# A change to a kernel

A Trainium2 kernel in raw Bass. Each change is traced through the code before it is run; then its result is given, and at the end why.

## The inputs

From the reference program:

~~~python
D_MODEL = 1024
BATCH = 1
SEQ = 512
DEPTH = 2
RMS_EPS = 1e-6
ROPE_THETA = 500000.0
HEAD_DIM = 64
ROPE_DIMS = HEAD_DIM // 4
Q_BLOCK = 128
NEG_INF = -1e30
MLSTM_HEADS = 4
MLSTM_HEAD_DIM = D_MODEL // 2 // MLSTM_HEADS
MLSTM_W = MLSTM_HEADS * MLSTM_HEAD_DIM
MLSTM_CHUNK = 64
CONV_WIDTH = 4
DIFF_HEADS = 4
DIFF_HEAD_DIM = D_MODEL // 2 // DIFF_HEADS // 2
DIFF_W = DIFF_HEADS * 2 * DIFF_HEAD_DIM
NSA_HEADS = D_MODEL // HEAD_DIM
NSA_KV_HEADS = 4
NSA_HEAD_DIM = HEAD_DIM
NSA_Q_W = NSA_HEADS * NSA_HEAD_DIM
NSA_KV_W = NSA_KV_HEADS * NSA_HEAD_DIM
CMP_BLOCK = 32
CMP_STRIDE = 16
CMP_HIDDEN = 256
SEL_BLOCK = 64
N_SEL = 6
N_LOCAL = 2
WINDOW = 256
NSA_Q_BLOCK = 32
FORCE_SCORE = 1e4
FFN_HIDDEN = -(-8 * D_MODEL // (3 * 256)) * 256
EVEN_SPLITS = (2 * MLSTM_W, MLSTM_W, MLSTM_W, MLSTM_HEADS, MLSTM_HEADS, DIFF_W, DIFF_W, DIFF_W)
ODD_SPLITS = (NSA_Q_W,) + (NSA_KV_W,) * 6 + (3 * NSA_HEADS,)
kernel_name = "hybrid_mlstm_diffattn_nsa_swiglu"
~~~

The reference program's inputs, by name, type and shape:

~~~text
x: float32 [1, 512, 1024]
l0_mix_norm: float32 [1024]
l0_w_in: float32 [1024, 3592]
l0_conv_w: float32 [4, 1024]
l0_b_igate: float32 [4]
l0_b_fgate: float32 [4]
l0_mlstm_norm: float32 [4, 128]
l0_lam_q1: float32 [64]
l0_lam_k1: float32 [64]
l0_lam_q2: float32 [64]
l0_lam_k2: float32 [64]
l0_diff_norm: float32 [4, 128]
l0_w_out: float32 [1024, 1024]
l0_ffn_norm: float32 [1024]
l0_w_gate: float32 [1024, 2816]
l0_w_up: float32 [1024, 2816]
l0_w_down: float32 [2816, 1024]
l1_mix_norm: float32 [1024]
l1_w_in: float32 [1024, 2608]
l1_cmp_pos_k: float32 [32, 64]
l1_cmp_w1_k: float32 [2048, 256]
l1_cmp_w2_k: float32 [256, 64]
l1_cmp_pos_v: float32 [32, 64]
l1_cmp_w1_v: float32 [2048, 256]
l1_cmp_w2_v: float32 [256, 64]
l1_b_gate: float32 [16, 3]
l1_w_out: float32 [1024, 1024]
l1_ffn_norm: float32 [1024]
l1_w_gate: float32 [1024, 2816]
l1_w_up: float32 [1024, 2816]
l1_w_down: float32 [2816, 1024]
final_norm: float32 [1024]
~~~

## The kernel

This version passes the check below. Parts that the changes do not touch are left out, as marked.

~~~python
from contextlib import ExitStack
import concourse.bass as bass
from concourse import mybir
ALU = mybir.AluOpType
ACT = mybir.ActivationFunctionType
AX = mybir.AxisListType
F32 = mybir.dt.float32
F32R = mybir.dt.float32r
P = 128
D = 1024
T = 512
KT = D // P
# ... lines 13 to 31 left out
K_IDENT, K_ONES, K_ROPEC, K_ROPES, K_CAUSAL, K_WIN = 0, 128, 256, 768, 1280, 1792
K_CADD, K_VIS, K_TRI, K_SEL, K_KLT, K_SA, K_SB, K_HALF, K_END = 2176, 2304, 2336, 2464, 2976, 3040, 3048, 3056, 3088
def shape_constants():
# ... lines 35 to 48 left out
    c[:, K_CAUSAL + T - P:K_CAUSAL + T] = np.where(col[None, :] <= r[:, None], 0.0, -BIG)
# ... lines 50 to 60 left out
    c[:, K_KLT:K_KLT + 64] = (np.arange(8)[None, :] < np.arange(8)[:, None]).reshape(1, 64)
# ... lines 62 to 77 left out
             + run("WO1", 8) + run("UP1", 2 * HT) + run("DN1", 16))
UNITS = len(UNIT_LIST)
AT = {unit: u for u, unit in enumerate(UNIT_LIST)}
FIRST = {name: AT[name, 0] for name, _ in UNIT_LIST}
HALVED = [u + 1 for u, (name, _) in enumerate(UNIT_LIST) if name in ("C1K", "C1V") and UNIT_LIST[u + 1][0] != "VSW"]
WIDTH = {"IF": KT * 8, "GT": KT * 48, "DN0": UNIT, "DN1": UNIT}
def stage_of(u):
    return UNIT_LIST[u]
def loads_of(u):
    return 2 if stage_of(u)[0] == "VSW" else 1
def loads_in_slot(u):
    return sum(loads_of(v) for v in range(u % RAW, u + 1, RAW))
TILES = ([("X", b) for b in range(8)] + [("PAR", 0)]
         + [("VD", i) for i in range(4)] + [("IF", 0)] + [("VM", i) for i in range(4)]
         + [unit for unit in L0_UNITS if unit[0] in ("QD", "KD", "QK", "O")]
         + [("WO0", m) for m in range(8)] + [("UP0", t) for t in range(2 * HT)] + [("DN0", m) for m in range(8)]
         + [("KC", 0), ("KC", 1), ("VC", 0), ("VC", 1), ("KS", 0), ("KS", 1), ("KW", 0), ("KW", 1)]
         + [("Q", m) for m in range(5)] + [("KCD", 0), ("Q", 5), ("Q", 6), ("Q", 7), ("GT", 0)]
         + [("VSW", i) for i in range(4)]
         + [("OC", k) for k in range(8)] + [(kind, k) for k in range(16) for kind in ("OB", "OT")]
         + [("WO1", m) for m in range(8)] + [("UP1", t) for t in range(2 * HT)] + [("DN1", m) for m in range(8)])
SLOTS = 20
SLOT0 = AT["QD", 0]
DECAY_AT = (9, 15, 19, 23)
def block_at(i):
    return i * (i + 1) // 2 * P
def plan_banks():
    bank, used, nxt, turn = {}, [0] * 8, 0, 0
    for kind, k in TILES:
        if kind in ("DN0", "DN1"):
            b, nxt = k % 2, 2
        elif kind in ("UP0", "UP1"):
            b, nxt = k % ABANKS, 0
        elif kind == "IF":
            b = 6
        elif (kind, k) == ("QD", 0):
            b = 7
        elif kind in ("QD", "KD", "QK", "O"):
            b, turn = turn, 1 - turn
        elif kind == "OC":
            b = k % 2
        elif kind in ("OB", "OT"):
            b = int(kind == "OT")
        elif kind == "WO0":
            b = (1, 0, 2, 3)[k % 4]
        else:
            b, nxt = nxt % ABANKS, nxt + 1
        bank[kind, k] = (b, used[b])
        used[b] += 1
    return bank
BANK = plan_banks()
SWAP = [i + 8 if i < 8 else i - 8 if i < 16 else i for i in range(32)]
SET_ORDER = [(3, 1), (2, 1), (2, 0), (3, 0), (1, 1), (1, 0), (0, 1), (0, 0)]
NSETS = TT * 2 * HEADS
DUP_AT = [("KS", 1), ("KW", 0), ("KW", 1), ("Q", 0)]
CMP_FIRST = {("VC", 1): 0, ("KS", 0): 1, ("KS", 1): 4, ("KW", 0): 7, ("KW", 1): 10, ("Q", 0): 13, ("Q", 1): 16,
             ("Q", 2): 19, ("Q", 3): 22, ("Q", 4): 25, ("Q", 5): 28, ("Q", 6): 30}
def cmp_entries(unit):
    if unit not in CMP_FIRST:
        return range(0)
    return range(CMP_FIRST[unit], min([e for e in CMP_FIRST.values() if e > CMP_FIRST[unit]] + [2 * CHUNKS]))
def set_of(n):
    batch = n // 8
    return *SET_ORDER[batch // 2], 8 * (batch % 2) + n % 8
def set_tiles(i, win):
    return min(i + 1, 3) if win else i + 1
def set_keys(i, win):
    return slice((i + 1 - set_tiles(i, win)) * P, (i + 1) * P)
def values_at(b):
    return 8 * b + 12
def sums_turned_at(b):
    i, win, _ = set_of(8 * b)
    return values_at(b) + 2 * set_tiles(i, win)
ROWS_AT = (130, 130, 132, 134)
def rows_at(n):
    return [q for q, at in enumerate(ROWS_AT) if at == n]
def batches_at(at, n):
    return [b for b in range(NSETS // 8) if at(b) == n]
TAKES = []
for _n in range(0, NSETS, 2):
    TAKES += [(_n, 2)] if set_tiles(*set_of(_n)[0:2]) <= 2 else [(_n, 1), (_n + 1, 1)]
TAKE_OF = {first + k: t for t, (first, count) in enumerate(TAKES) for k in range(count)}
def on_act(t):
    return t % 3 == 0
def taken_before(t):
    return sum(on_act(k) == on_act(t) for k in range(t + 1))
def turn_bank(n):
    return 2 + (n // 2 if TAKES[TAKE_OF[n]][1] == 2 else n) % 2
def turn_column(n):
    return n % 2 * set_tiles(*set_of(n)[0:2]) * P if TAKES[TAKE_OF[n]][1] == 2 else 0
def taken_first(n):
    return [max(TAKE_OF[m] for m in range(n) if turn_bank(m) == turn_bank(n) and TAKE_OF[m] < TAKE_OF[n])] if n >= 2 else []
def gain_at(n, m, it=0):
    c = GAIN[n] + m
    return slice(c, c + 1) if isinstance(it, int) else bass.ds(it * 2 + c, 1)
def tile_at(m, it=0, step=2):
    return slice(m * T, (m + 1) * T) if isinstance(it, int) else bass.ds(it * (step * T) + m * T, T)
def trunk(nc, A, consts, out):
    with ExitStack() as ctx:
        at = [(nc.sbuf_base + 31) // 32 * 32]
        def place(name, width, dt=F32, offset=None):
            o = at[0] if offset is None else offset
            if offset is None:
                at[0] += (4 * width + 31) // 32 * 32
            return nc.alloc_sbuf_tensor_at(name, [P, width], dt, offset=o)[:, :]
        sems = {}
        def S(name):
            if name not in sems:
                sems[name] = ctx.enter_context(nc.semaphore(name))
            return sems[name]
        kc = place("shape_constants", K_END)
        par = place("feature_params", PROWS)
        hT = place("residual", KT * T)
        y_at = at[0]
        yh = place("y_high", KT * T, F32R)
        yl = place("y_low", KT * T, F32R)
        rinv = place("rinv", T)
        raw = [place(f"raw{s}", UNIT) for s in range(RAW)]
        wh = [place(f"w_high{s}", UNIT, F32R) for s in range(SPL)]
        wl = [place(f"w_low{s}", UNIT, F32R) for s in range(SPL)]
        tmp = [place(f"work{s}", 516) for s in range(4)]
        rcol = place("rcol", 4)
        msq = place("msq", 4)
        ssx = place("ssx", 4)
        bif = place("bias_if", 2)
        bgate = place("bias_gate", 48)
        lams = place("lam_sums", 2)
        lame = place("lam_exps", 2)
        neglam = place("neg_lambda", 4)
        w2k = place("w2k", 256)
        w2v = place("w2v", 128)
        ucol = place("u_col", 16)
        densq = place("den_sq", 4)
        em2col = place("exp_neg2m_col", 16)
        hss = place("head_sumsq", 32)
        hrc = place("head_rms", 32)
        gates = place("gates", 192)
        nmx = place("neg_max", 16)
        rsum = place("row_sum", 16)
        coef = place("coef", 16)
        kcd = place("kc_dup", 128)
        hid = place("cmp_hidden", 256)
        neghalf = place("neg_half", 32)
        arena = (at[0] + 127) // 128 * 128
        assert arena + 4 * 2 * HT * T <= nc.sbuf_usable_end, (arena + 4 * 2 * HT * T, nc.sbuf_usable_end)
        def row(name, first, rows, dt=F32):
            return place(name, rows * T, dt, arena + 4 * first * T)
        qk = row("qk_m", 0, 8)
        vm = place("v_m", 4 * VMW, F32, arena + 4 * 8 * T)
        so = row("sig_o", 13, 4)
        qd = row("q_d", 17, 4)
        kd = row("k_d", 21, 4)
        vd = row("v_d", 25, 4)
        sn = [row(f"step{s}", 29 + s, 1) for s in range(8)]
        decay = [row("decay0", 13, 3), row("decay1", 29, 3), row("decay2", 25, 4)]
        nmb = row("neg_m_rows", 37, 4)
        pT = [row(f"diff_probs_T{s}", 41 + s, 1) for s in range(2)]
        osb = [place(f"head_rows{s}", P, F32, arena + 4 * (43 * T + s * P)) for s in range(2)]
        osq = place("head_squares", P, F32, arena + 4 * (43 * T + 2 * P))
        mixh = [row("mix_high_m", 4, 4, F32R), row("mix_high_d", 21, 4, F32R)]
        mixl = [row("mix_low_m", 0, 4, F32R), row("mix_low_d", 17, 4, F32R)]
        xnat = row("x_rows", 29, 8)
        grow = row("gate_rows", 29, 8)
        prow = row("param_rows", 37, 1)
        lamv = row("lam_vectors", 38, 1)
        xsq = row("x_squares", 39, 2)
        ipre, fpre = row("i_pre", 41, 1)[0:4, :], row("f_pre", 42, 1)[0:4, :]
# ... lines 245 to 248 left out
        selm = row("sel_mask", 0, 4)
        tk = row("topk_work", 4, 2)
# ... lines 251 to 270 left out
        ident = kc[:, K_IDENT:K_IDENT + P]
        ones = kc[:, K_ONES:K_ONES + P]
        ropec, ropes = kc[:, K_ROPEC:K_ROPEC + T], kc[:, K_ROPES:K_ROPES + T]
# ... lines 274 to 285 left out
        def v_dst(name, i):
            if name == "VD":
                return vd[:, tcol(i)].rearrange("p (h n) -> p h n", n=P)
# ... lines 289 to 302 left out
        def tcol(m):
            return slice(m * T, (m + 1) * T)
# ... lines 305 to 361 left out
        def take_probs(eng, t):
            n, count = TAKES[t]
# ... lines 364 to 378 left out
        def _(sp):
            sp.dma_start(kc[:, 0:256], consts[:, 0:256]).then_inc(S("ident_in"), 16)
# ... lines 381 to 421 left out
            sp.dma_start(kc[:, 256:K_END], consts[:, 256:K_END]).then_inc(S("consts_in"), 16)
# ... lines 423 to 434 left out
        def _(pe):
# ... lines 436 to 441 left out
            def feature_unit(u, tile, y_ready=None, it=0, per=0, uses=0, mid=None, source=None):
# ... lines 443 to 446 left out
                for k in range(KT):
                    if y_ready:
                        pe.wait_ge(S(y_ready[0]), y_ready[1] + k)
                    mm = mm3(ps(tile)[:, :], wh[s][:, col(k)], wl[s][:, col(k)], high[:, tcol(k)], low[:, tcol(k)],
# ... lines 451 to 456 left out
            def token_unit(u, tiles, j, fresh=False, behind=None):
                s = u % SPL
                unit_split(u)
                for i, tile in enumerate(tiles):
                    if j == 0:
                        wait_bank(pe, tile)
                    for kk in range(2):
# ... lines 464 to 467 left out
                        mm = mm3(ps(tile)[:, :], yh[:, y], yl[:, y], wh[s][:, tcol(kk)], wl[s][:, tcol(kk)],
# ... lines 469 to 475 left out
            def gate_spread(i):
# ... lines 477 to 485 left out
                else:
                    pe.matmul(aux[:, i, :], kc[0:4, K_SEL + (i - 1) * P:K_SEL + i * P],
                              grow[0:4, 6 * T:7 * T], start=True, stop=True).then_inc(S("negM_rows"), 1)
            def narrow_unit(u, tile, n):
# ... lines 490 to 492 left out
                for k in range(KT):
                    mm = mm3(ps(tile)[0:n, :], wh[s][:, k * n:(k + 1) * n], wl[s][:, k * n:(k + 1) * n],
                             yh[:, tcol(k)], yl[:, tcol(k)], k == 0, k == KT - 1)
# ... lines 496 to 518 left out
            for w in range(10):
                pe.matmul(aux[:, 0, 0:256], ident, kc[:, 0:256], start=True, stop=True)
# ... lines 521 to 529 left out
            pe.matmul(aux[:, 0, :], kc[0:4, K_SEL + 3 * P:K_SEL + 4 * P],
# ... lines 531 to 608 left out
            def mixed_product(c, k, first, last):
                u, r = FIRST["WO0"] + c, tcol(k % 4)
# ... lines 611 to 637 left out
            def ffn(layer):
# ... lines 639 to 650 left out
                def down_unit(c, it):
# ... lines 652 to 656 left out
                    for k in range(HALF):
                        g = tcol(half * HALF + k)
# ... lines 659 to 915 left out
        def _(act):
# ... lines 917 to 964 left out
            def post(u):
                name, j = stage_of(u)
                if name in ("VM", "VD") and j == 3:
# ... lines 968 to 971 left out
                    if name == "VM":
                        act.wait_ge(S("negM_rows"), 4)
                        act.activation(nmb[:, tcol(3)], aux[:, 0, :], ACT.Copy).then_inc(S("negM_taken"), 1)
# ... lines 975 to 984 left out
                elif name == "VM" and j == 2:
                    act.wait_ge(S("u_col"), 1)
                    act.activation(em2col, aux[:, 0, 16:32], ACT.Exp, scale=2.0).then_inc(S("exp_negm"), 1)
                    for h in range(3):
                        act.wait_ge(S("negM_rows"), h + 1)
                        act.activation(nmb[:, tcol(h)], aux[:, 1 + h, :], ACT.Copy).then_inc(S("negM_taken"), 1)
# ... lines 991 to 1020 left out
                elif name == "VSW":
                    if j == 0:
                        act.wait_ge(S("hidden_turned"), 2)
                        act.wait_ge(S("v_hidden_zero"), 2)
                        for hc in range(2):
                            turned = aux[:, 3, hc * P:hc * P + CCOLS].rearrange("p (g n) -> p g n", n=NCMP)
                            act.activation(vhid[hc].rearrange("p (g h n) -> p g h n", h=4, n=CPAD)[:, :, :, 0:NCMP],
                                           turned.unsqueeze(2).to_broadcast([P, GROUPS, 4, NCMP]), ACT.Copy)\
# ... lines 1029 to 1032 left out
                    if j == 3:
                        for i in (0, 2):
                            act.wait_ge(S("rows_done"), i + 1)
                            taken_scaled(vsw[:, tcol(i)], (name, i), i)
# ... lines 1037 to 1039 left out
            def duplicate_keys(k):
# ... lines 1041 to 1043 left out
                for g in range(2):
                    for half in range(2):
                        o = act.activation(dst[64 * half:64 * half + 64, tcol(2 * (k % 2) + g)],
# ... lines 1047 to 1156 left out
            def silu(q):
                m = q // 2 + 4 * (q % 2)
                act.wait_ge(S("conv"), 3 * (q + 1))
                act.activation(qk[:, tcol(m)], tmp[2 + q % 2][:, 0:T], ACT.Silu).then_inc(S("qk_done"), 1)
            for s in range(SLOTS):
# ... lines 1162 to 1177 left out
                if name == "O":
                    wait_taken(act, (name, j))
                    act.activation(so[:, tcol(j)], so[:, tcol(j)], ACT.Sigmoid).then_inc(S("sig_o"), 1)
# ... lines 1181 to 1207 left out
            for n in range(0, sums_turned_at(NSETS // 8 - 1) + 2, 2):
# ... lines 1209 to 1222 left out
                for t, (first, _count) in enumerate(TAKES):
# ... lines 1224 to 1249 left out
        def _(dve):
# ... lines 1251 to 1256 left out
            def mean_square(n):
# ... lines 1258 to 1263 left out
                dve.tensor_scalar(msq, src, 1.0 / D, EPS, ALU.mult, ALU.add).then_inc(S("msq"), 1)
            def norm_diag(n):
                dve.wait_ge(S("rcol"), n + 1)
                dve.tensor_tensor(tmp[3][:, 0:T].rearrange("p (i t) -> p i t", t=P),
                                  ident.unsqueeze(1).to_broadcast([P, TT, P]),
                                  rcol.unsqueeze(2).to_broadcast([P, TT, P]), ALU.mult).then_inc(S("norm_diag"), 1)
# ... lines 1270 to 1298 left out
            def lam_sums():
                for k in range(2):
                    a = lamv[:, 128 * k:128 * k + 64]
                    dve.tensor_tensor_reduce(a, a, lamv[:, 128 * k + 64:128 * k + 128], 1.0, 0.0, ALU.mult, ALU.add,
                                             lams[:, k:k + 1]).then_inc(S("lam_sums"), 1)
            def lam_full():
                dve.wait_ge(S("lam_exps"), 1)
                dve.tensor_scalar(neglam[:, 0:1], lame[:, 1:2], lame[:, 0:1], -LAM_INIT, ALU.subtract, ALU.add)\
# ... lines 1307 to 1309 left out
            def rope_steps(r, src, dst, entries):
# ... lines 1311 to 1321 left out
                dve.tensor_tensor(dst, a, b, ALU.add).then_inc(s, 1)
                for e in entries[2:]:
                    cmp_low(e)
            def post(u):
# ... lines 1326 to 1329 left out
                elif name == "IF":
# ... lines 1331 to 1336 left out
                    dve.tensor_scalar(fpre, fpre, bif[0:4, 1:2], None, ALU.add).then_inc(S("f_pre"), 1)
# ... lines 1338 to 1346 left out
                elif name == "VSW":
                    if j == 0:
                        dve.wait_ge(S("gates_turned"), 1)
                        dve.tensor_tensor(gates.rearrange("p (i n) -> p i n", n=48),
                                          aux[:, 2, 0:192].rearrange("p (i n) -> p i n", n=48),
                                          bgate.unsqueeze(1).to_broadcast([P, TT, 48]), ALU.add)\
# ... lines 1353 to 1376 left out
                elif name == "Q":
                    wait_unit(dve, u)
                    r = 12 + j
                    take(qraw[:, tcol(j)], ("Q", j)).then_inc(bank_free(("Q", j)), 1)
# ... lines 1381 to 1384 left out
                    rope_steps(r, qraw[:, tcol(j)], qrot[:, tcol(j)], cmp_entries((name, j)))
# ... lines 1386 to 1415 left out
                elif name in ("WO0", "WO1"):
                    wait_unit(dve, u)
                    dve.tensor_tensor(hT[:, tcol(j)], ps((name, j))[:, :], hT[:, tcol(j)], ALU.add)\
# ... lines 1419 to 1422 left out
            def token_take(u, dst):
                name, _ = stage_of(u)
                dve.wait_ge(S("rows_done"), 2)
                for i in (1, 3):
                    if i == 3:
                        wait_unit(dve, u)
                    dve.tensor_scalar(dst[:, tcol(i)], ps((name, i))[:, :], rcol[:, i:i + 1], None, ALU.mult)\
                       .then_inc(bank_free((name, i)), 1)
            def cmp_shift(i):
# ... lines 1432 to 1435 left out
                dve.tensor_tensor(tmp[i % 2][:, 0:T].rearrange("p (k a n) -> p a k n", a=2, n=CPAD),
                                  aux[:, 0:2, 0:256].rearrange("p a (k n) -> p a k n", n=CPAD),
                                  kc[:, K_CADD + i * CPAD:K_CADD + (i + 1) * CPAD].unsqueeze(1).unsqueeze(1)
                                  .to_broadcast([P, 2, 8, CPAD]), ALU.add).then_inc(S("c_masked"), 1)
# ... lines 1440 to 1442 left out
                dve.tensor_tensor(x3, x3, nmx.unsqueeze(2).to_broadcast([P, 16, CPAD]), ALU.subtract)\
                   .then_inc(S("c_shifted"), 1)
            def cmp_probs(i):
                x3 = tmp[i % 2][:, 0:T].rearrange("p (h n) -> p h n", n=CPAD)
                dve.wait_ge(S("c_exp"), i + 1)
                dve.tensor_reduce(rsum, x3, AX.X, ALU.add).then_inc(S("c_rsum"), 1)
                dve.wait_ge(S("c_rsum"), i + 1)
                dve.reciprocal(coef, rsum).then_inc(S("c_coef"), 1)
                if i == 0:
                    dve.tensor_tensor(x3, x3, kc[:, K_VIS:K_VIS + CPAD].unsqueeze(1).to_broadcast([P, 16, CPAD]),
# ... lines 1453 to 1455 left out
                dve.tensor_tensor(x3, x3, coef.unsqueeze(2).to_broadcast([P, 16, CPAD]), ALU.mult)\
                   .then_inc(S("c_probs"), 1)
            def cmp_low(e):
# ... lines 1459 to 1461 left out
                dve.scalar_tensor_tensor(out=kpl[:, k].rearrange("p (g n) -> p g n", n=NCMP), in0=cmp_view(v, c),
                                         scalar=par[:, C_POSK + e:C_POSK + e + 1],
                                         in1=kph[:, k].bitcast(F32).rearrange("p (g n) -> p g n", n=NCMP),
                                         op0=ALU.add, op1=ALU.subtract).then_inc(S("cmp_low"), 1)
            def gate_rows():
                g = [grow[0:4, tcol(k)] for k in range(8)]
# ... lines 1468 to 1473 left out
                dve.tensor_tensor_scan(g[2], g[7], g[1], 0.0, ALU.mult, ALU.add).then_inc(s, 1)
                dve.wait_ge(s, 3)
                dve.scalar_tensor_tensor(out=g[3], in0=ipre, scalar=bif[0:4, 0:1], in1=g[2],
                                         op0=ALU.add, op1=ALU.subtract).then_inc(s, 1)
# ... lines 1478 to 1499 left out
            def down_post(layer, m, it=0):
                wait_unit(dve, FIRST[f"DN{layer}"] + 2 * m + 1, it, 4)
                tile = (f"DN{layer}", m)
                dve.tensor_tensor(hT[:, tile_at(m, it, 2)], ps(tile)[:, :], hT[:, tile_at(m, it, 2)], ALU.add)\
# ... lines 1504 to 1536 left out
            def head_mean(n):
                m, h, i = step(n)
                dve.wait_ge(S("o_sq"), n + 1)
                if m == 0:
                    r0 = rsum[:, 2 * (n % 8):2 * (n % 8) + 1]
                    dve.scalar_tensor_tensor(out=hss[:, n:n + 1], in0=r0, scalar=r0, in1=hss[:, n:n + 1],
                                             op0=ALU.mult, op1=ALU.add).then_inc(S("o_mean"), 1)
                else:
# ... lines 1545 to 1550 left out
                    dve.tensor_tensor(hss[:, n:n + 1], hss[:, n:n + 1], d2, ALU.add).then_inc(S("o_mean"), 1)
            def diff_max(n):
# ... lines 1553 to 1555 left out
                for j in range(2):
                    s, c = 2 * (n % 4) + j, 2 * (n % 8) + j
                    dve.wait_ge(S("d_scores"), 2 * n + j + 1)
                    dve.tensor_tensor_reduce(sn[s][:, 0:w], aux[:, j, 0:w], kc[:, K_CAUSAL + T - w:K_CAUSAL + T],
                                             -(HD ** -0.5), BIG, ALU.add, ALU.min, nmx[:, c:c + 1])\
                       .then_inc(S("d_max"), 1)
            def diff_mix(n):
# ... lines 1563 to 1571 left out
                dve.scalar_tensor_tensor(out=a, in0=b, scalar=coef[:, c + 1:c + 2], in1=a,
                                         op0=ALU.mult, op1=ALU.add).then_inc(S("d_mix"), 1)
# ... lines 1574 to 1592 left out
                    dve.scalar_tensor_tensor(out=num(k)[:, col(i)], in0=TR, scalar=gain,
                                             in1=so[:, 3 * T + i * P:3 * T + (i + 1) * P],
                                             op0=ALU.mult, op1=ALU.mult).then_inc(S("o_num"), 1)
                else:
                    dve.tensor_scalar(num(k)[:, col(i)], TR, gain, None, ALU.mult).then_inc(S("o_num"), 1)
            def work(b):
                if b < 16:
                    diff_max(b)
                elif 17 <= b < 33:
                    weigh(b - 1)
                if 5 <= b < 37:
                    head_num(b - 5)
                if 1 <= b < 17:
                    diff_mix(b - 1)
            def head_low(k, turn, cols=slice(0, T)):
                h = k % 4
                r = slice(h * T + cols.start, h * T + cols.stop)
                dve.wait_ge(S("mix_high"), turn + 1)
                dve.tensor_tensor(mixl[k // 4][:, r], num(k)[:, cols], mixh[k // 4][:, r].bitcast(F32), ALU.subtract)\
                   .then_inc(S("mix_low"), 1)
            for s in range(SLOTS):
                u = SLOT0 + s
                name, j = UNIT_LIST[u]
                e = 2 * s - 4
                if e >= 4:
                    head_mean(e - 4)
                wait_unit(dve, u)
                if name in ("QD", "KD"):
                    if s >= 2:
                        dve.wait_ge(S("rope_done"), 3 * (s - 1))
                    take(tmp[s % 2][:, 0:T], (name, j)).then_inc(bank_free((name, j)), 1)
                    wait_taken(dve, (name, j))
                    rope_swap(s, tmp[s % 2][:, 0:T])
                elif name == "QK":
                    q = s - 8
                    if q < 2:
                        dve.wait_ge(S("rope_done"), 21 + 3 * q)
                        dve.memset(tmp[q][:, 0:3], 0.0).then_inc(S("cin_pad"), 1)
                    take(tmp[q % 2][:, 3:3 + T], (name, j)).then_inc(bank_free((name, j)), 1)
                else:
                    take(so[:, tcol(j)], (name, j)).then_inc(bank_free((name, j)), 1)
                if e >= 0:
                    work(e)
                split_low(dve, u + SPL)
                if name == "QK":
                    acc = tmp[2 + q % 2][:, 0:T]
                    if q < 2:
                        dve.wait_ge(S("cin_pad"), q + 1)
                    dve.wait_ge(S("conv_first"), q + 1)
                    for k in (2, 1, 0):
                        if k < 2:
                            dve.wait_ge(S("conv"), 3 * q + 2 - k)
                        dve.scalar_tensor_tensor(out=acc, in0=tmp[q % 2][:, k:k + T],
                                                 scalar=par[:, C_CONV + 8 * k + j:C_CONV + 8 * k + j + 1], in1=acc,
                                                 op0=ALU.mult, op1=ALU.add).then_inc(S("conv"), 1)
                if s in (7, 9, 11, 13):
                    head_low(4 + (s - 7) // 2, (s - 7) // 2)
                if s >= 17:
                    h = s - 17
                    dve.wait_ge(S("sig_o"), h + 2)
                    dve.tensor_tensor(num(h), num(h), so[:, tcol(h)], ALU.mult).then_inc(S("head_gated"), 1)
                    head_low(h, 4 + h)
                if e >= 0:
                    if 4 <= e + 1 < 36:
                        head_mean(e - 3)
                    work(e + 1)
            head_low(3, 7, slice(0, 3 * P))
            work(2 * SLOTS - 4)
            head_low(3, 8, slice(3 * P, T))
            for u in range(FIRST["WO0"], FIRST["UP0"]):
                if u < FIRST["UP0"] - 1:
                    split_low(dve, u + SPL)
                post(u)
            ffn(0)
            for u in range(FIRST["KC"], FIRST["WO1"]):
                split_low(dve, u + SPL)
                post(u)
            def gate_of(i, half, branch):
                return gates[:, 48 * i + 24 * half:48 * i + 24 * half + 24]\
                    .rearrange("p (h b) -> p h b", b=3)[:, :, branch]
# ... lines 1673 to 1684 stand in the diff
                    dve.tensor_reduce(ph.rearrange("p (g n) -> p g n", n=CPAD),
                                      tmp[1][:, 0:T].rearrange("p (g h n) -> p g n h", h=4, n=CPAD), AX.X, ALU.add)\
                       .then_inc(s, 1)
                elif k == 1:
                    dve.tensor_reduce(imp, j4[:, :, 0:3], AX.X, ALU.add).then_inc(s, 1)
                elif k == 2:
                    dve.scalar_tensor_tensor(out=imp, in0=j4[:, :, 3], scalar=0.5, in1=imp, op0=ALU.mult, op1=ALU.add)\
                       .then_inc(s, 1)
                elif k == 3:
                    dve.scalar_tensor_tensor(out=i8, in0=ph.rearrange("p (g j r) -> p g j r", j=8, r=4)[:, :, 0:7, 3],
                                             scalar=0.5, in1=i8, op0=ALU.mult, op1=ALU.add).then_inc(s, 1)
                elif k == 4:
                    dve.tensor_tensor(s3, imp.rearrange("p (g j) -> p g j", j=8),
                                      kc[:, K_SA:K_SA + 8].unsqueeze(1).to_broadcast([P, 4, 8]), ALU.mult)\
                       .then_inc(s, 1)
# ... lines 1700 to 1727 stand in the diff
                    tile = ("OC", 2 * i + half)
                    dve.wait_ge(S("c_sum"), 2 * i + half + 1)
                    g = gate_of(i, half, 0)
                    dve.tensor_tensor(oacc[:, i * D + half * T:i * D + (half + 1) * T].rearrange("p (h d) -> p h d", d=HD),
                                      ps(tile)[:, :].rearrange("p (h d) -> p h d", d=HD),
                                      g.unsqueeze(2).to_broadcast([P, 8, HD]), ALU.mult).then_inc(bank_free(tile), 1)
            def set_max(n):
                i, win, h = set_of(n)
                w = set_tiles(i, win) * P
                if n >= 8:
                    dve.wait_ge(S("s_turned"), n - 7)
                dve.wait_ge(S("s_scores"), n + 1)
                if win:
                    mask = kc[:, K_WIN + 3 * P - w:K_WIN + 3 * P]
                elif i < TT - 1:
                    mask = kc[:, K_CAUSAL + T - w:K_CAUSAL + T]
                else:
                    mask = selm[:, tcol(h // 4)]
                    if h % 4 == 0:
                        dve.wait_ge(S("topk"), 16)
                dve.tensor_tensor_reduce(sr[n % 8][:, 0:w], SCORE[n % 4][:, 0:w], mask, -(HD ** -0.5), BIG,
                                         ALU.add, ALU.min, nmx[:, n % 16:n % 16 + 1]).then_inc(S("s_max"), 1)
            def batch_coef(b):
                i, win, h = set_of(8 * b)
                c = 8 * (b % 2)
                dve.wait_ge(S("s_exp"), 8 * b + 8)
                if b >= 2:
                    wait_taken(dve, ("OT", b - 2))
                dve.reciprocal(coef[:, c:c + 8], rsum[:, c:c + 8]).then_inc(S("s_recip"), 1)
                dve.wait_ge(S("s_recip"), b + 1)
                dve.tensor_tensor(coef[:, c:c + 8], coef[:, c:c + 8], gate_of(i, h // 8, 1 + win), ALU.mult)\
                   .then_inc(S("s_coef"), 1)
            def batch_out(b):
                c = 8 * (b % 2)
                tile = ("OT", b)
                dve.wait_ge(S("sums_turned"), b + 1)
                dve.wait_ge(S("s_coef"), b + 1)
                if b >= 2:
                    dve.wait_ge(S("o_added"), b - 1)
                dve.tensor_tensor(tmp[b % 2][:, 0:T].rearrange("p (g a d) -> p a g d", g=2, d=HD),
                                  ps(tile)[:, :].rearrange("p (a g d) -> p a g d", g=2, d=HD),
                                  coef[:, c:c + 8].rearrange("p (g a) -> p a g", a=4).unsqueeze(3)
                                  .to_broadcast([P, 4, 2, HD]), ALU.mult)\
                   .then_inc(bank_free(tile), 1)
            def rows_low(q):
                i, half = TT - 1 - q // 2, q % 2
                dve.wait_ge(S("mix_high"), MIXED + q + 1)
                dve.tensor_tensor(ol.rearrange("p (m t) -> p m t", t=T)[:, 4 * half:4 * half + 4, col(i)],
                                  SCORE[q % 4].rearrange("p (m t) -> p m t", t=P),
                                  oh.bitcast(F32).rearrange("p (m t) -> p m t", t=T)[:, 4 * half:4 * half + 4, col(i)],
                                  ALU.subtract).then_inc(S("mix_low"), 1)
            for n in range(0, sums_turned_at(NSETS // 8 - 1) + 4, 2):
                if n < NSETS:
                    set_max(n)
# ... lines 1782 to 1788 stand in the diff
                        take_probs(dve, t)
                if n >= 10 and n % 8 == 2 and n < NSETS + 10:
                    batch_coef(n // 8 - 1)
                for b in batches_at(sums_turned_at, n - 2):
                    batch_out(b)
                for q in rows_at(n):
                    rows_low(q)
            for q in range(4, 8):
                rows_low(q)
            for u in range(FIRST["WO1"], FIRST["UP1"]):
                if u < FIRST["UP1"] - 1:
                    split_low(dve, u + SPL)
                post(u)
            ffn(1)
            for h in range(2):
                tokens = slice(256 * h, 256 * h + 256)
                dve.wait_ge(S("half_done"), h + 1)
                dve.tensor_tensor(hT[:, 7 * T + 256 * h:7 * T + 256 * h + 256], ps(("DN1", 7 - h))[:, tokens],
                                  hT[:, 7 * T + 256 * h:7 * T + 256 * h + 256], ALU.add).then_inc(S("half_added"), 1)
                dve.wait_ge(S("half_cols"), h + 1)
                dve.tensor_scalar(msq[:, 2 * h:2 * h + 2],
                                  aux[:, 0, 4 * h:4 * h + 4].rearrange("p (i w) -> p i w", w=2)[:, :, 0],
                                  1.0 / D, EPS, ALU.mult, ALU.add).then_inc(S("msq"), 1)
                dve.wait_ge(S("out_scale"), h + 1)
                for i in (2 * h, 2 * h + 1):
                    dve.wait_ge(S("fin_low"), i + 1)
                    dve.tensor_scalar(orow[:, i * D:i * D + T], FIN[i][0][:, :], rcol[:, i:i + 1], None, ALU.mult)\
                       .then_inc(S("out_low"), 1)
        @block.gpsimd
        def _(pool):
            pool.memset(neghalf, -0.5).then_inc(S("half_ready"), 1)
            pool.wait_ge(S("half_ready"), 1)
            pool.memset(vm.rearrange("p (s n) -> p s n", n=P + 1)[:, :, P:P + 1], 1.0).then_inc(S("ones_in"), 1)
            pool.wait_ge(S("raw_in1"), 16)
            pool.dma_start(bif[0:4, 0:1], A["l0_b_igate"].unsqueeze(1)).then_inc(S("small_in"), 16)
            pool.dma_start(bif[0:4, 1:2], A["l0_b_fgate"].unsqueeze(1)).then_inc(S("small_in"), 16)
            pool.dma_start(bgate, A["l1_b_gate"].rearrange("h b -> (h b)").partition_broadcast(P))\
               .then_inc(S("small_in"), 16)
            for n, name in enumerate(("l0_lam_q1", "l0_lam_k1", "l0_lam_q2", "l0_lam_k2")):
                pool.dma_start(lamv[:, 64 * n:64 * n + 64], A[name].partition_broadcast(P)).then_inc(S("small_in"), 16)
            for hc in range(2):
                for dup in range(2):
                    pool.dma_start(w2k[:, hc * P + dup * HD:hc * P + (dup + 1) * HD],
                                  A["l1_cmp_w2_k"][hc * P:(hc + 1) * P, :]).then_inc(S("small_in"), 16)
                pool.dma_start(w2v[:, col(hc, HD)], A["l1_cmp_w2_v"][hc * P:(hc + 1) * P, :])\
                   .then_inc(S("small_in"), 16)
            def rms(n):
                pool.wait_ge(S("msq"), n + 1)
                pool.tensor_tensor(rcol, msq, neghalf[:, 0:4], ALU.pow).then_inc(S("rcol"), 1)
            def rope(r, src, dst):
                s = S("rope_done")
                pool.wait_ge(S("swapped"), r + 1)
                a, b = tmp[r % 2][:, 0:T], tmp[2 + r % 2][:, 0:T]
                pool.tensor_tensor(a, src, ropec, ALU.mult).then_inc(s, 1)
                pool.tensor_tensor(b, b, ropes, ALU.mult).then_inc(s, 1)
                pool.wait_ge(s, 3 * r + 2)
                pool.tensor_tensor(dst, a, b, ALU.add).then_inc(s, 1)
            def sum_square(n, m, it=0):
                base = 9 * (n - 1)
                pool.wait_ge(S("sq"), 8 * (n - 1) + m + 1 + it * 2)
                pool.wait_ge(S("sq_sum"), base + m + 1 + it * 2)
                pool.tensor_tensor(tmp[0][:, 0:T], tmp[0][:, 0:T], tmp[1 + m % 2][:, 0:T], ALU.add)\
                    .then_inc(S("sq_sum"), 1)
            def clear_sum(n):
                pool.wait_ge(S("sq"), 8 * (n - 1) + 1)
                pool.memset(tmp[0][:, 0:T], 0.0).then_inc(S("sq_sum"), 1)
            def ffn(layer):
                rms(1 + 2 * layer)
                def product(t, it=0):
                    pool.wait_ge(S("silu"), HT * layer + t + 1 + it * 2)
                    wait_taken(pool, (f"UP{layer}", 2 * t + 1), it, 1)
                    up = tmp[2 * (t % 2) + 1][:, 0:T]
                    pool.tensor_tensor(up, tmp[2 * (t % 2)][:, 0:T], up, ALU.mult).then_inc(S("ffn_prod"), 1)
                product(0)
                product(1)
                with pool.Fori(0, HT // 2 - 1) as it:
                    product(2, it)
                    product(3, it)
                n = 2 + 2 * layer
                clear_sum(n)
                with pool.Fori(0, KT // 2 - layer) as it:
                    sum_square(n, 0, it)
                    sum_square(n, 1, it)
                if layer == 1:
                    sum_square(n, 6)
            def head_power(n):
                pool.wait_ge(S("o_mean"), n + 1)
                pool.tensor_tensor(hrc[:, n:n + 1], hss[:, n:n + 1], neghalf[:, 0:1], ALU.pow).then_inc(S("o_rms"), 1)
            def decay_log(h, i):
                d = decay_of(h, i)
                if h == 0:
                    pool.wait_ge(S("negM_taken"), 4)
                elif h == 1:
                    pool.wait_ge(S("d_turned"), 14)
                else:
                    pool.wait_ge(S("o_sum"), 16)
                for s in range(i + 1):
                    o = pool.tensor_scalar(d[:, col(s)],
                                           nmb[:, h * T + i * P:h * T + (i + 1) * P],
                                           ucol[:, 4 * s + h:4 * s + h + 1], 0.0, ALU.add, ALU.min)
                if i == 3:
                    o.then_inc(S("m_log"), 1)
            def decay_cut(h):
                pool.wait_ge(S("m_exp"), h + 1)
                if h == 3:
                    pool.wait_ge(S("m_exp_last"), 1)
                for i in range(TT):
                    d = decay_of(h, i)[:, col(i)]
                    o = pool.tensor_tensor(d, d, kc[:, K_TRI:K_TRI + P], ALU.mult)
                o.then_inc(S("m_cut"), 1)
            def work(b):
                if 4 <= b < 36:
                    head_power(b - 4)
                for h in range(4):
                    if b == DECAY_AT[h]:
                        decay_log(h, 0)
                        decay_log(h, 1)
                    if b == DECAY_AT[h] + 1:
                        decay_log(h, 2)
                    if b == DECAY_AT[h] + 2:
                        decay_log(h, 3)
                    if b == DECAY_AT[h] + 3:
                        decay_cut(h)
            rms(0)
            pool.wait_ge(S("consts_in"), 16)
            for s in range(SLOTS):
                if s >= 2:
                    work(2 * s - 4)
                if s < 8:
                    rope(s, tmp[s % 2][:, 0:T], (kd if s % 2 else qd)[:, tcol(s // 2)])
                if s >= 2:
                    work(2 * s - 3)
            clear_sum(1)
            for m in range(KT):
# ... lines 1923 to 1929 stand in the diff
                if b:
                    pool.wait_ge(S("o_added"), b)
                pool.tensor_tensor(o, o, tmp[b % 2][:, 0:T], ALU.add).then_inc(S("o_added"), 1)
            clear_sum(3)
            for m in range(KT):
                sum_square(3, m)
            ffn(1)
            for h in range(2):
                half = slice(2 * h, 2 * h + 2)
                pool.wait_ge(S("msq"), 4 + h + 1)
                pool.tensor_tensor(rcol[:, half], msq[:, half], neghalf[:, half], ALU.pow).then_inc(S("out_scale"), 1)
_INS = ['x', 'l0_mix_norm', 'l0_w_in', 'l0_conv_w', 'l0_b_igate', 'l0_b_fgate', 'l0_mlstm_norm', 'l0_lam_q1',
        'l0_lam_k1', 'l0_lam_q2', 'l0_lam_k2', 'l0_diff_norm', 'l0_w_out', 'l0_ffn_norm', 'l0_w_gate', 'l0_w_up',
        'l0_w_down', 'l1_mix_norm', 'l1_w_in', 'l1_cmp_pos_k', 'l1_cmp_w1_k', 'l1_cmp_w2_k', 'l1_cmp_pos_v',
        'l1_cmp_w1_v', 'l1_cmp_w2_v', 'l1_b_gate', 'l1_w_out', 'l1_ffn_norm', 'l1_w_gate', 'l1_w_up', 'l1_w_down',
        'final_norm']
def kernel(**inputs):
    import numpy as _np
    import concourse.bacc as _bacc
    from concourse import mybir as _mybir
    from concourse.bass_utils import run_bass_kernel_spmd as _run
    nc = _bacc.Bacc("TRN2", target_bir_lowering=False, num_devices=1)
    arrays, aps = {}, {}
    for name in _INS:
        a = _np.ascontiguousarray(inputs[name])
        arrays[f"in_{name}_dram"] = a
        aps[name] = nc.dram_tensor(f"in_{name}_dram", a.shape, _mybir.dt.from_np(a.dtype), kind="ExternalInput").ap()
    arrays["shape_consts_dram"] = shape_constants()
    consts = nc.dram_tensor("shape_consts_dram", (P, K_END), _mybir.dt.float32, kind="ExternalInput").ap()
    out = nc.dram_tensor("out_0_dram", (1, T, D), _mybir.dt.float32, kind="ExternalOutput").ap()
    trunk(nc, aps, consts, out)
    r = _run(nc, [arrays], core_ids=[0])
    return r.results[0]["out_0_dram"]
~~~

## The check

Each version is built for the chip and then run in the instruction-level simulator with its race detector on. The run must end, and the outputs must be finite and agree with the reference within bounds. A version can fail by a data race, a semaphore race, a deadlock, NaN or inf, wrong values, a read of memory that it has not written, or a refusal by the build. The simulator fills memory that was never written with NaN and refuses most reads of bytes that still belong to an earlier tile.

## Change 1, to the kernel above

~~~diff
--- before.py
+++ after.py
@@ -1673,12 +1673,10 @@
             def select_step(k):
                 s = S("topk")
                 ph, imp, score, rank, selb = tk[:, 0:128], tk[:, 128:160], tk[:, 160:192], tk[:, 192:224], tk[:, 224:256]
-                gt, eq = tk[:, 256:512], tk[:, 512:768]
+                gt = tk[:, 256:512]
                 j4 = ph.rearrange("p (b r) -> p b r", r=4)
                 i8 = imp.rearrange("p (g j) -> p g j", j=8)[:, :, 1:8]
                 s3 = score.rearrange("p (g j) -> p g j", j=8)
-                other = s3.unsqueeze(2).to_broadcast([P, 4, 8, 8])
-                own = s3.unsqueeze(3).to_broadcast([P, 4, 8, 8])
                 if k:
                     dve.wait_ge(s, k)
                 if k == 0:
@@ -1700,28 +1698,10 @@
                 elif k == 5:
                     dve.tensor_tensor(s3, s3, kc[:, K_SB:K_SB + 8].unsqueeze(1).to_broadcast([P, 4, 8]), ALU.add)\
                        .then_inc(s, 1)
-                elif k == 6:
-                    dve.tensor_tensor(gt.rearrange("p (g j k) -> p g j k", j=8, k=8), other, own, ALU.is_gt)\
-                       .then_inc(s, 1)
-                elif k == 7:
-                    dve.tensor_tensor(eq.rearrange("p (g j k) -> p g j k", j=8, k=8), other, own, ALU.is_equal)\
-                       .then_inc(s, 1)
-                elif k == 8:
-                    dve.tensor_tensor(eq.rearrange("p (g m) -> p g m", m=64), eq.rearrange("p (g m) -> p g m", m=64),
-                                      kc[:, K_KLT:K_KLT + 64].unsqueeze(1).to_broadcast([P, 4, 64]), ALU.mult)\
-                       .then_inc(s, 1)
-                elif k == 9:
-                    dve.tensor_tensor(gt, gt, eq, ALU.add).then_inc(s, 1)
                 elif k == 10:
                     dve.tensor_reduce(rank, gt.rearrange("p (b k) -> p b k", k=8), AX.X, ALU.add).then_inc(s, 1)
-                elif k == 11:
+                else:
                     dve.tensor_scalar(selb, rank, NSEL - 0.5, -BIG, ALU.is_ge, ALU.mult).then_inc(s, 1)
-                else:
-                    g = k - 12
-                    dve.tensor_tensor(selm[:, tcol(g)].rearrange("p (j t) -> p j t", j=8),
-                                      kc[:, K_CAUSAL:K_CAUSAL + T].rearrange("p (j t) -> p j t", j=8),
-                                      selb[:, 8 * g:8 * g + 8].unsqueeze(2).to_broadcast([P, 8, 64]), ALU.add)\
-                       .then_inc(s, 1)
             def cmp_out(i):
                 dve.wait_ge(S("gates"), 1)
                 for half in range(2):
@@ -1782,7 +1762,7 @@
                     set_max(n + 1)
                 if n < 8:
                     cmp_out(n // 2)
-                if 2 <= n < 34:
+                if n // 2 - 1 in (0, 1, 2, 3, 4, 5, 10, 11):
                     select_step(n // 2 - 1)
                 for t, (first, _count) in enumerate(TAKES):
                     if first in (n - 4, n - 3) and not on_act(t):
@@ -1923,7 +1903,35 @@
                 sum_square(1, m)
             ffn(0)
             rms(2)
+            def select_compare():
+                s = S("topk")
+                gt, eq = tk[:, 256:512], tk[:, 512:768]
+                s3 = tk[:, 160:192].rearrange("p (g j) -> p g j", j=8)
+                other = s3.unsqueeze(2).to_broadcast([P, 4, 8, 8])
+                own = s3.unsqueeze(3).to_broadcast([P, 4, 8, 8])
+                pool.wait_ge(s, 6)
+                pool.tensor_tensor(gt.rearrange("p (g j k) -> p g j k", j=8, k=8), other, own, ALU.is_gt)\
+                    .then_inc(s, 1)
+                pool.tensor_tensor(eq.rearrange("p (g j k) -> p g j k", j=8, k=8), other, own, ALU.is_equal)\
+                    .then_inc(s, 1)
+                pool.wait_ge(s, 8)
+                pool.tensor_tensor(eq.rearrange("p (g m) -> p g m", m=64), eq.rearrange("p (g m) -> p g m", m=64),
+                                   kc[:, K_KLT:K_KLT + 64].unsqueeze(1).to_broadcast([P, 4, 64]), ALU.mult)\
+                    .then_inc(s, 1)
+                pool.wait_ge(s, 9)
+                pool.tensor_tensor(gt, gt, eq, ALU.add).then_inc(s, 1)
+            def select_masks():
+                pool.wait_ge(S("topk"), 12)
+                selb = tk[:, 224:256]
+                for g in range(4):
+                    pool.tensor_tensor(selm[:, tcol(g)].rearrange("p (j t) -> p j t", j=8),
+                                       kc[:, K_CAUSAL:K_CAUSAL + T].rearrange("p (j t) -> p j t", j=8),
+                                       selb[:, 8 * g:8 * g + 8].unsqueeze(2).to_broadcast([P, 8, 64]), ALU.add)\
+                        .then_inc(S("topk"), 1)
+            select_compare()
             for b in range(NSETS // 8):
+                if b == 1:
+                    select_masks()
                 i, win, h = set_of(8 * b)
                 wait_taken(pool, ("OT", b))
                 o = oacc[:, i * D + (h // 8) * T:i * D + (h // 8 + 1) * T]
~~~

### Trace

1. The hunks in order.
 - Hunk 1: `select_step` on the Vector queue loses the `eq`, `other` and `own` views; `gt` stays at `tk[:, 256:512]`.
 - Hunk 2: branches 6 to 9 and the mask branch leave; `else` is now the old step 11, which writes `selb`.
 - Hunk 3: the call runs only for k in 0 to 5, 10 and 11.
 - Hunk 4: the GpSimd queue gains `select_compare` (`gt`, `eq`, semaphore `topk`) and `select_masks` (`selm`, `topk`). The first is called before the batch loop, the second at its b == 1. No PSUM bank and no new allocation.

2. Steps per trip. The Vector loop advances n by 2 and calls k = n // 2 - 1. n=0 gives -1, not in the tuple. n=2,4,6,8,10,12 give k=0..5. n=14 to 20 give 6 to 9, skipped. n=22 gives 10 and n=24 gives 11. From n=26 k is 12 or more, so nothing runs. The `else` is therefore reached only with k=11, and its line is the old k=11 line.

3. Values of `topk`. Vector steps 0 to 5 bring it to 6, each later one having waited for `k`. GpSimd `pool.wait_ge(s, 6)`, then is_gt gives 7 and is_equal gives 8; `wait_ge(s, 8)`, mult gives 9; `wait_ge(s, 9)`, add gives 10. Vector k=10 does `dve.wait_ge(s, 10)` and gives 11; k=11 waits 11 and gives 12. GpSimd waits 12 and four masks give 13 to 16. `set_max` waits 16. The total equals the old 16, so the printed wait in `set_max` keeps its meaning.

4. Can different increments meet one wait, now that two engines raise `topk`? At wait 6, GpSimd has added nothing, and Vector cannot add its seventh before 10. At wait 8 both the is_gt and is_equal increments are needed, whichever lands first, since Vector is held. At 9 and 10 there is one outstanding increment each. At 11 only step 10 can supply it; at 12 only step 11; at 16 all four masks are required. The engines hand over strictly, so each threshold names one set of increments.

5. Are the comparison inputs ready? `score` is written by k=4 and k=5, k=5 after wait 5, and its increment is the sixth. The GpSimd wait of 6 orders the reads of `tk[:, 160:192]`; the view there matches the old `score.rearrange("p (g j) -> p g j", j=8)`. `kc` columns at K_KLT and K_CAUSAL come with the load that raises `consts_in`; GpSimd ran `pool.wait_ge(S("consts_in"), 16)` before its slot loop. Both reads find written bytes.

6. Same-engine hazards on GpSimd. `eq` is written by is_equal and rewritten in place by mult after wait 8. The add reads `gt` (counted by 8) and `eq` (counted by 9) after wait 9. is_gt and is_equal have no wait between them but write disjoint ranges, 256:512 and 512:768, and only read `score`. The Trainium skill warns that Q7 cores are not ordered with each other when one reads another core's partitions; here every operand starts at partition 0, and the semaphore waits stand between producer and consumer anyway. The four masks write different `tcol(g)`, and all read `selb` after 12.

7. Return to Vector. Step 10 reads `gt` after 10, which is the completion of the add, and writes `rank`; step 11 reads `rank` after 11. `set_max` reads `selm` for i=3, win=0. `SET_ORDER[3]` is (3, 0), so these are batches 6 and 7, n=48 to 63. The wait for 16 is at h=0,4,8,12; the first, at n=48, covers the rest in queue order. The masks are published before any read.

8. Do the earlier owners of the bytes conflict with the new writer? `tk` starts at row 4, `selm` at rows 0 to 3. Lines 251 to 270 that place other layer-1 views are left out. The old `gt` write was at n=14; GpSimd's is after the sixth increment at n=12, and `selm` moves from n=26..32 to after n=24. By n=8 all four `cmp_out` calls have waited for `c_sum`, so compressed attention's work is behind Vector, and waiting on Vector's increment inherits its earlier waits. No printed access of those bytes falls in the small gap. Later writers: Vector's read of `selm` follows 16, so anything ordered behind that is ordered behind GpSimd's writes too.

9. Could GpSimd sit in a wait that Vector needs it to leave? `select_compare` follows `rms(2)`, and the next old GpSimd work was batch 0 of `OT`. Vector reaches n=12 needing nothing further from GpSimd: layer-1 rope is `rope_steps` on Vector, and printed GpSimd code has none there. `values_at(0)` is 12 with three tiles, so `sums_turned_at(0)` is 18 and `batch_out(0)` runs at n=20. GpSimd then adds batch 0 and gives `o_added` 1 before the masks. Vector's n=22 waits 10, already granted independently of batch 0; n=24 gives 12.

10. Does the mask wait block Vector through `o_added`? `batch_out(1)`: `values_at(1)` is 20, sums turned 26, so n=28, and b=1 has no `o_added` wait. `batch_out(2)` needs 1, already given. `batch_out(3)` needs 2, which GpSimd gives after the masks, released at n=24. Batches continue as before, and the last one is untouched. No cycle appears; hidden PE and Activation waits keep the same totals of `o_added` and `bank_free`.

11. Operand legality. All are SBUF fp32 with no PSUM, which GpSimd cannot reach. The comparison operands have partition plus three free dims (4, 8, 8), with step 0 on one of them, the same instruction form that Vector used. The Trainium skill lists `tensor_tensor` for GpSimd; it does not say whether is_gt and is_equal are accepted there. The printed queue already uses pow, mult, add and min. Results are 0 and 1, so the sums and rank are exact.

12. Weighing: counts, hand-overs, first reads and release order all close. The riskiest new access is the GpSimd write of `selm` beside Vector's `set_max`, closed by `dve.wait_ge(S("topk"), 16)`. What remains is the acceptance of comparisons on GpSimd and the left-out placements. The forecast is that the version passes.

Verdict before the run: it passes the check (chance of passing: 84 in 100).

### Result

The version was refused by the build.

~~~text
AssertionError: tensor_tensor on nc.gpsimd: is_gt with in0 dt.float32, in1 dt.float32 and out dt.float32 has no Pool-engine datapath: with a floating-point out the Pool engine runs only pow, or add, subtract and mult on floating-point inputs (neuron-cc: NCC_IBIR766 "the Pool engine only supports pow/add/subtract/mult for float TensorTensor", or NCC_IXCG966 / NCC_IXCG083 when in0 is a 32- or 64-bit integer); use nc.vector.tensor_tensor
  line 1968, in kernel: trunk(nc, aps, consts, out)
  line 1797, in trunk: @block.gpsimd
  line 1931, in _: select_compare()
  line 1913, in select_compare: pool.tensor_tensor(gt.rearrange("p (g j k) -> p g j k", j=8, k=8), other, own, ALU.is_gt)\
~~~

## Trying a fix

The build refuses `ALU.is_gt` in `select_compare`, line 1913, reached from the call at line 1931. With a floating-point out, a Pool `tensor_tensor` runs only pow, add, subtract and mult on floating-point inputs. Here `score` and `gt` are views of the float32 `tk`. Hunk 4 put the comparison on that queue; step 11 had left its acceptance open. The next instruction, `ALU.is_equal` into `eq`, is the same slip and would be refused next. The mult, the add and the four mask adds are within the list. A repair can supply both comparisons from Vector as increments 7 and 8 of `topk`, between step 5 and the mult on GpSimd. The old branches 6 and 7 do that at n=14 and n=16, with exact zeros and ones, and six of the eight moved instructions stay on GpSimd.

~~~diff
--- before.py
+++ after.py
@@ -1674,8 +1674,10 @@
                 s = S("topk")
                 ph, imp, score, rank, selb = tk[:, 0:128], tk[:, 128:160], tk[:, 160:192], tk[:, 192:224], tk[:, 224:256]
-                gt = tk[:, 256:512]
+                gt, eq = tk[:, 256:512], tk[:, 512:768]
                 j4 = ph.rearrange("p (b r) -> p b r", r=4)
                 i8 = imp.rearrange("p (g j) -> p g j", j=8)[:, :, 1:8]
                 s3 = score.rearrange("p (g j) -> p g j", j=8)
+                other = s3.unsqueeze(2).to_broadcast([P, 4, 8, 8])
+                own = s3.unsqueeze(3).to_broadcast([P, 4, 8, 8])
                 if k:
                     dve.wait_ge(s, k)
@@ -1698,4 +1700,10 @@
                 elif k == 5:
                     dve.tensor_tensor(s3, s3, kc[:, K_SB:K_SB + 8].unsqueeze(1).to_broadcast([P, 4, 8]), ALU.add)\
+                       .then_inc(s, 1)
+                elif k == 6:
+                    dve.tensor_tensor(gt.rearrange("p (g j k) -> p g j k", j=8, k=8), other, own, ALU.is_gt)\
+                       .then_inc(s, 1)
+                elif k == 7:
+                    dve.tensor_tensor(eq.rearrange("p (g j k) -> p g j k", j=8, k=8), other, own, ALU.is_equal)\
                        .then_inc(s, 1)
                 elif k == 10:
@@ -1763,5 +1771,5 @@
                 if n < 8:
                     cmp_out(n // 2)
-                if n // 2 - 1 in (0, 1, 2, 3, 4, 5, 10, 11):
+                if n // 2 - 1 in (0, 1, 2, 3, 4, 5, 6, 7, 10, 11):
                     select_step(n // 2 - 1)
                 for t, (first, _count) in enumerate(TAKES):
@@ -1907,12 +1915,4 @@
                 s = S("topk")
                 gt, eq = tk[:, 256:512], tk[:, 512:768]
-                s3 = tk[:, 160:192].rearrange("p (g j) -> p g j", j=8)
-                other = s3.unsqueeze(2).to_broadcast([P, 4, 8, 8])
-                own = s3.unsqueeze(3).to_broadcast([P, 4, 8, 8])
-                pool.wait_ge(s, 6)
-                pool.tensor_tensor(gt.rearrange("p (g j k) -> p g j k", j=8, k=8), other, own, ALU.is_gt)\
-                    .then_inc(s, 1)
-                pool.tensor_tensor(eq.rearrange("p (g j k) -> p g j k", j=8, k=8), other, own, ALU.is_equal)\
-                    .then_inc(s, 1)
                 pool.wait_ge(s, 8)
                 pool.tensor_tensor(eq.rearrange("p (g m) -> p g m", m=64), eq.rearrange("p (g m) -> p g m", m=64),
~~~

Every floating-point `tensor_tensor` moved to GpSimd is now a mult or an add. Vector raises `topk` to 8 by n=16, GpSimd to 10, Vector to 12 at n=22 and n=24, and the masks to 16 before the first reader at n=48. GpSimd's first wait needs nothing later than n=16, before `batch_out(0)` at n=20. The remaining risk is a left-out earlier access to the bytes of `selm` or `tk` that Vector's increments do not order. It seems small. Chance of passing: 88 in 100.

The patched version passed the check.

The run confirms that the build accepts the patched version and that the counts of `topk` and the data agree with the check; it was not run on a chip. The patch cures the fault and gives up only the move of the two comparisons to GpSimd. The mult, the add and the masks stay there, now behind a wait for 8. The left-out accesses to `selm` and `tk`, a guess in the forecast, brought no failure.

## Why change 1 failed

The deciding rule comes from the message: a Pool `tensor_tensor` with a floating-point output has a short list of operations, and comparisons are not on it. The assertion falls while the instruction is being created, so no semaphore or data order is involved. Before the change both comparisons ran on `dve`, and that placement kept them clear of the rule.

On a chip. The build refuses this version, so no program exists and nothing reaches a chip.

The trace in hindsight. Step 11 went wrong. It reached the right question, whether GpSimd accepts the two comparisons, and then carried on from "The printed queue already uses pow, mult, add and min". That list gave no support for acceptance: every `pool.tensor_tensor` in the printed kernel uses pow, mult or add, and the `min` belongs to a `pool.tensor_scalar` in `decay_log`, a different instruction form. "The same instruction form that Vector used" was taken as legality on another engine. Step 12 named the acceptance of comparisons as remaining, yet ranked the `selm` write as the riskiest access.

The counts in steps 2 and 3 hold on recount: the Vector calls fall at n=2 to 12, 22 and 24, and `topk` ends at 16. Step 9's figures also hold: `set_of(0)` gives (3, 1), three window tiles, so 12 + 6 = 18. The patched version adds the calls at n=14 and n=16 and keeps the total of 16.

To carry over. When a `tensor_tensor` moves from the Vector queue to GpSimd, check its ALU operation and dtypes against what Pool accepts: for a floating-point output, pow, or add, subtract and mult on floating-point inputs. An operation seen in a GpSimd `tensor_scalar` does not vouch for a `tensor_tensor`.
